# Transformer block with two gated FFNs and an attention and gating mixer

A Trainium2 kernel in Tile, and a series of changes to it. Each change is traced through the code, then its result is given.

The kernel keeps the residual `xres` in SBUF and runs a gated FFN, a mixer and a second gated FFN over it, multiplying most of its fp32 data as high and low F32R halves with three matmuls per product. `gemm` is the plain product, while `gemm_seven` replaces the eight block products of a listed group with seven, using block sums of the activations from `block_sums` and of the weights in `T` and in the loaded tile. Side work such as transposes, block sums and evacuation stages waits in `pending`, and each plain k step runs one entry (in `gemm`, `rate` entries) through `tick()`. `early` returns the stages that move P1, P5, P6 and P7 out of PSUM, and `gemm_seven` puts them at the front of `pending` two plain steps after the last listed group. Tagged pools hand out slots in first-write order, and dependencies between the traced instructions order the engines.

## The inputs

The reference program's inputs, by name, type and shape:

~~~text
x: float32 [1, 256, 2048]
positions: int32 [1, 256]
norm_ffn1: float32 [1, 2048]
ffn1_w_gate: float32 [1, 2048, 5632]
ffn1_w_up: float32 [1, 2048, 5632]
ffn1_w_down: float32 [1, 5632, 2048]
norm_mix: float32 [1, 2048]
w_in: float32 [1, 2048, 10320]
q_norm: float32 [1, 128]
k_norm: float32 [1, 128]
idx_k_norm: float32 [1, 64]
sgu_v_norm: float32 [1, 1024]
sgu_w_s: float32 [1, 8, 128, 128]
sgu_b_s: float32 [1, 8, 128]
w_up_attn: float32 [1, 1024, 2048]
w_up_sgu: float32 [1, 1024, 2048]
w_out: float32 [1, 2048, 2048]
norm_ffn2: float32 [1, 2048]
ffn2_w_gate: float32 [1, 2048, 5632]
ffn2_w_up: float32 [1, 2048, 5632]
ffn2_w_down: float32 [1, 5632, 2048]
~~~

## The kernel

This version passes the check below. Parts that the changes do not touch are left out, as marked.

~~~python
import math
from collections import deque
from contextlib import ExitStack
from functools import partial
import numpy as np
import concourse.bass as bass
import concourse.tile as tile
from concourse import mybir
from concourse.masks import make_identity
from concourse._compat import with_exitstack
F32 = mybir.dt.float32
F32R = mybir.dt.float32r
I32 = mybir.dt.int32
U16 = mybir.dt.uint16
AF = mybir.ActivationFunctionType
ALU = mybir.AluOpType
AX = mybir.AxisListType
P = 128
S = 256
NT = S // P
D = 2048
KD = D // P
FF = 5632
KF = FF // P
H = 8
DH = 128
HI = 16
DI = 64
ATT = H * DH
CHUNK = 64
TOPK = 64
SGU = 1024
G = 8
EPS = 1e-6
NEG = -3.0e38
MARK = -3.4e38
PEN = -1.0e30
MAGIC = 1.5 * 2.0 ** 23
MAGIC_HI = 1.5 * 2.0 ** 35
C_Q, C_K, C_V, C_QI, C_U, C_VS, C_GA, C_GB = 0, 1024, 2048, 3072, 4176, 5200, 6224, 8272
QIK = HI * DI + DI + HI
def inv_freq(rot):
    e = np.arange(0, rot, 2, dtype=np.float32) / np.float32(rot)
    return [float(np.float32(np.float64(500000.0) ** np.float64(-v))) for v in e]
def inv_two_pi_pieces(n, bits):
    digits = 0x28BE60DB9391054A7F09D5F47D4D377036D8A5664F10E410
    total = 192
    out = []
    shift = 2 + bits
    for i in range(n):
        hi = (digits >> (total - shift)) & ((1 << bits) - 1)
        out.append(float(hi) * 2.0 ** (-shift))
        shift += bits
    return out
@with_exitstack
def block_kernel(ctx: ExitStack, tc: tile.TileContext, x, positions, norm_ffn1, ffn1_w_gate, ffn1_w_up,
                 ffn1_w_down, norm_mix, w_in, q_norm, k_norm, idx_k_norm, sgu_v_norm, sgu_w_s, sgu_b_s,
                 w_up_attn, w_up_sgu, w_out, norm_ffn2, ffn2_w_gate, ffn2_w_up, ffn2_w_down, out):
    nc = tc.nc
    const = ctx.enter_context(tc.tile_pool(name="const", bufs=1))
    act = ctx.enter_context(tc.tile_pool(name="act", bufs=1))
    wraw = ctx.enter_context(tc.tile_pool(name="wraw", bufs=3))
    wsp = ctx.enter_context(tc.tile_pool(name="wsp", bufs=4))
    tmp = ctx.enter_context(tc.tile_pool(name="tmp", bufs=8))
    small = ctx.enter_context(tc.tile_pool(name="small", bufs=4))
    psA = ctx.enter_context(tc.tile_pool(name="psA", bufs=6, space=bass.MemoryType.PSUM))
    psT = ctx.enter_context(tc.tile_pool(name="psT", bufs=2, space=bass.MemoryType.PSUM))
    cnt = [0]
    def uid(s):
        cnt[0] += 1
        return f"{s}_{cnt[0]}"
    def ttile(shape=None):
        return tmp.tile(shape or [P, 512], F32, tag="t", name=uid("t"))
    def stile(n):
        return small.tile([P, n], F32, tag=f"s{n}", name=uid("s"))
    def bank(shape=None):
        return psA.tile(shape or [P, 512], F32, tag="acc", name=uid("acc"))
    def trbank(shape):
        return psT.tile(shape, F32, tag="tr", name=uid("tr"))
    pending = deque()
    def later(*stages):
        pending.extend(stages)
    def tick(n=1):
        for _ in range(min(n, len(pending))):
            pending.popleft()()
    def flush():
        tick(len(pending))
    const.tile([P, 152], F32, name="pad")
    xres = act.tile([P, NT, D], F32, tag="xres", name="xres")
    def load_x(kp):
        nc.sync.dma_start(xres[:, :, kp * 256:(kp + 1) * 256],
                          x[0, :, kp * 256:(kp + 1) * 256].rearrange("(t p) c -> p t c", p=P))
    gT = const.tile([P, 3 * KD], F32, name="gT")
    def load_gain(eng, dst, g):
        eng.dma_start(dst, g[0, :].rearrange("(k p) -> k p", p=P))
    gain1 = ttile([KD, P])
    load_gain(nc.sync, gain1, norm_ffn1)
    load_x(0)
    ident = const.tile([P, P], F32, name="ident")
    make_identity(nc, ident)
    ones = const.tile([P, P], F32, name="ones")
    nc.gpsimd.memset(ones, 1.0)
    mhalf = const.tile([P, 8], F32, name="mhalf")
    nc.gpsimd.memset(mhalf, -0.5)
    warm = const.tile([P, 8], F32, name="warm")
    nc.scalar.copy(warm, mhalf)
    def turn_gain(i, g):
        tr = trbank([P, 512])
        nc.tensor.transpose(tr[:, :KD], g, ident[:KD, :KD])
        nc.vector.tensor_copy(gT[:, i * KD:(i + 1) * KD], tr[:, :KD])
    rows = {}
    bT = const.tile([P, G], F32, name="bT")
    gq = const.tile([P, DH], F32, name="gq")
    gk = const.tile([P, DH], F32, name="gk")
    gki = const.tile([P, DI], F32, name="gki")
    def small_loads():
        rows["r"] = r = ttile([KD, 3, P])
        load_gain(nc.gpsimd, r[:, 0, :], norm_mix)
        load_gain(nc.gpsimd, r[:, 1, :], norm_ffn2)
        nc.gpsimd.dma_start(r[:G, 2, :], sgu_b_s[0])
        nc.gpsimd.dma_start(gq, q_norm.to_broadcast([P, DH]))
        nc.gpsimd.dma_start(gk, k_norm.to_broadcast([P, DH]))
        nc.gpsimd.dma_start(gki, idx_k_norm.to_broadcast([P, DI]))
    def small_turns():
        r = rows["r"]
        turn_gain(1, r[:, 0, :])
        turn_gain(2, r[:, 1, :])
        tr = trbank([P, 512])
        nc.tensor.transpose(tr[:, :G], r[:G, 2, :], ident[:G, :G])
        nc.vector.tensor_copy(bT, tr[:, :G])
    NF = 24
    cosA = const.tile([P, NT, 32], F32, name="cosA")
    sinA = const.tile([P, NT, 32], F32, name="sinA")
    cosI = const.tile([P, NT, 16], F32, name="cosI")
    sinI = const.tile([P, NT, 16], F32, name="sinI")
    def rope_tables():
        posi = small.tile([P, NT], I32, tag="posi", bufs=1, name="posi")
# ... lines 138 to 140 left out
        invf = small.tile([P, NF], F32, tag="invf", bufs=1, name="invf")
        for i, v in enumerate(inv_freq(32) + inv_freq(16)):
            nc.gpsimd.memset(invf[:, i:i + 1], v)
        W = NT * NF
        ang = small.tile([P, NT, NF], F32, tag="ang", bufs=1, name="ang")
        for t in range(NT):
            nc.vector.tensor_scalar(ang[:, t, :], invf, posf[:, t:t + 1], None, op0=ALU.mult)
        angr = small.tile([P, W], F32R, tag="angr", bufs=1, name="angr")
        av = ang.rearrange("p t f -> p (t f)")
        nc.vector.tensor_copy(angr, av)
        a2 = small.tile([P, 2, W], F32, tag="a2", bufs=1, name="a2")
        nc.vector.tensor_copy(a2[:, 0, :], angr.bitcast(F32))
        nc.vector.tensor_sub(a2[:, 1, :], av, angr.bitcast(F32))
        NP_ = 5
# ... lines 155 to 171 left out
        sn = small.tile([P, NT, NF], F32, tag="sn", bufs=1, name="sn")
# ... lines 173 to 178 left out
        cs = small.tile([P, NT, NF], F32, tag="cs", bufs=1, name="cs")
# ... lines 180 to 185 left out
    def split_to(hi, lo, src):
        nc.scalar.copy(hi, src)
        nc.vector.tensor_sub(lo, src, hi.bitcast(F32))
    def gemm(xh, xl, nk, load, widths, first=0, rate=1, lead=None, hook=None):
# ... lines 190 to 193 left out
        while k0 < nk:
            kg = min(1 if k0 < first else kmax, nk - k0)
            w = wraw.tile([P, 2048], F32, tag="w", name=uid("w"))
            wv = w[:, :kg * ncol].rearrange("p (k c) -> p k c", k=kg)
            load(k0, kg, wv)
            for kk in range(kg):
# ... lines 200 to 214 left out
                for part in parts:
                    a = offs[part[0]]
                    n = sum(widths[j] for j in part)
                    whi = wsp.tile([P, 1024], F32R, tag="wh", name=uid("wh"))
                    wlo = wsp.tile([P, 1024], F32R, tag="wl", name=uid("wl"))
                    with ExitStack() as order:
                        if lead is not None and k == 0:
                            for ins in lead:
                                order.enter_context(tc.issue_after(getattr(ins, "ins", ins)))
                        split_to(whi[:, :n], wlo[:, :n], wv[:, kk, a:a + n])
                    for j in part:
                        b = offs[j] - a
                        hl[j] = (whi[:, b:b + widths[j]], wlo[:, b:b + widths[j]])
                for t in range(NT):
                    sh = xh(k, t)
                    sl = xl(k, t)
                    for j, wd in enumerate(widths):
                        if k == 0:
                            banks[t][j] = bank()
                        o_ = banks[t][j][:, :wd]
                        whj, wlj = hl[j]
                        nc.tensor.matmul(o_, sh, whj, start=(k == 0), stop=False)
                        nc.tensor.matmul(o_, sl, whj, start=False, stop=False)
                        nc.tensor.matmul(o_, sh, wlj, start=False, stop=(k == nk - 1))
                if hook is not None:
                    hook(k)
                tick(rate)
            k0 += kg
        return banks
    def split_wide(src):
        n = src.shape[-1]
        whi = wsp.tile([P, 1024], F32R, tag="wh", name=uid("wh"))
        wlo = wsp.tile([P, 1024], F32R, tag="wl", name=uid("wl"))
        split_to(whi[:, :n], wlo[:, :n], src)
        return [(whi[:, o:o + 512], wlo[:, o:o + 512]) for o in range(0, n, 512)]
    def gemm_seven(new_T, xs, sums, nk, load, seven, early):
        acc = {}
        total = {}
        np_ = nk // 2
        for name in ("P1", "P5", "P6", "P7"):
            total[name] = len(seven)
        for name in ("P2", "P3", "P4"):
            total[name] = len(seven) + 2 * (np_ - len(seven))
        total["C22"] = 2 * (np_ - len(seven))
        done = {k: 0 for k in total}
        def product(name, st, w):
            (sh, sl), (wh, wl) = st, w
            if name not in acc:
                acc[name] = trbank([P, 512]) if name in ("P2", "P3") else bank()
            first = done[name] == 0
            done[name] += 1
            last = done[name] == total[name]
            nc.tensor.matmul(acc[name], sh, wh, start=first, stop=False)
            nc.tensor.matmul(acc[name], sl, wh, start=False, stop=False)
            nc.tensor.matmul(acc[name], sh, wl, start=False, stop=last)
        left = len(seven)
        wait = None
        for g in range(np_):
            w = wraw.tile([P, 2048], F32, tag="w", name=uid("w"))
            load(2 * g, 2, w.rearrange("p (k c) -> p k c", k=2))
            if g in seven:
                A11, A12, A22 = xs(2 * g, 0), xs(2 * g + 1, 0), xs(2 * g + 1, 1)
                S1, S2, S3, S4 = sums(g)
                T = new_T()
                B11, B12, B21, B22 = (w[:, i * 512:(i + 1) * 512] for i in range(4))
                nc.vector.tensor_sub(T[:, 0:512], B12, B11)
                nc.vector.tensor_sub(B12, B22, B12)
                nc.vector.tensor_add(T[:, 512:1024], B12, B11)
                b11, t3 = split_wide(w[:, 0:1024])
                product("P1", A11, b11)
                product("P7", S3, t3)
                t1, t2 = split_wide(T[:, 0:1024])
                product("P5", S1, t1)
                product("P6", S2, t2)
                b21, b22 = split_wide(w[:, 1024:2048])
                product("P2", A12, b21)
                product("P3", S4, b22)
                nc.vector.tensor_sub(B21, B21, T[:, 512:1024])
                t4, = split_wide(B21)
                product("P4", A22, t4)
                left -= 1
                if left == 0:
                    wait = 2
            else:
                for kk in range(2):
                    k = 2 * g + kk
                    B = split_wide(w[:, kk * 1024:(kk + 1) * 1024])
                    for t, names in enumerate((("P2", "P3"), ("P4", "C22"))):
                        for j, name in enumerate(names):
                            product(name, xs(k, t), B[j])
                    if wait is not None:
                        wait -= 1
                        if wait == 0:
                            pending.extendleft(reversed(early(acc["P1"], acc["P5"], acc["P6"], acc["P7"])))
                    tick()
        return [[acc["P2"], acc["P3"]], [acc["P4"], acc["C22"]]]
    def loader(wap, c0, ncol):
        def load(k0, kg, dst):
            nc.sync.dma_start(dst, wap[k0 * P:(k0 + kg) * P, c0:c0 + ncol].rearrange("(k p) c -> p k c", p=P))
        return load
    def turn(dst, src, join=None):
        n = src.shape[-1] // P
        planes = tmp.tile([P, 2, n * P], U16, tag="t", name=uid("pl"))
        nc.scalar.copy(planes, src.bitcast(U16).rearrange("p (c h) -> p h c", h=2))
        turned = tmp.tile([P, 2, n, P], U16, tag="t", name=uid("tu"))
        nc.sync.dma_start(turned.rearrange("p h j c -> p (h j) c"), planes.rearrange("p h c -> p (h c)"),
                          transpose=True)
        (join or nc.vector.tensor_copy)(dst.bitcast(U16).rearrange("p j (c h) -> p h j c", h=2), turned)
    def turn_split(hi, lo, src):
        full = ttile([P, 4, P])
        turn(full, src)
        split_to(hi, lo, full)
    def rsqrt_mean(dst, ss, n):
        w = dst.shape[-1]
        ms = stile(w)
        nc.vector.tensor_scalar(ms, ss, 1.0 / n, EPS, op0=ALU.mult, op1=ALU.add)
        nc.gpsimd.tensor_tensor(dst, ms, mhalf[:, :w], op=ALU.pow)
    class Normed:
        def __init__(self, gi, scale=False):
            self.scale = scale
            self.gi = gi
            self.h = act.tile([P, KD, S], F32R, tag="xTh", name=uid("xTh"))
            self.l = act.tile([P, KD, S], F32R, tag="xTl", name=uid("xTl"))
            self.ss = small.tile([P, NT, 4], F32, tag="ss", name=uid("ss"))
            self.rstd = small.tile([P, NT], F32, tag="rstd", name=uid("rstd"))
            self.pre = small.tile([P, NT], F32, tag="pre", bufs=2, name=uid("pre"))
            self.undo = small.tile([P, NT], F32, tag="undo", bufs=2, name=uid("undo"))
        def prescale(self, ss, n):
            rsqrt_mean(self.pre, ss, n)
            nc.vector.reciprocal(self.undo, self.pre)
        def scaled(self, kp):
            xs = ttile([P, NT, 256])
            for t in range(NT):
                nc.scalar.activation(xs[:, t, :], xres[:, t, kp * 256:(kp + 1) * 256], AF.Copy,
                                     scale=self.pre[:, t:t + 1])
            return xs
        def pair(self, kp):
            tr = trbank([P, 2, S])
            for j in range(2):
                k = kp * 2 + j
                for t in range(NT):
                    nc.tensor.transpose(tr[:, j, t * P:(t + 1) * P], xres[:, t, k * P:(k + 1) * P], ident)
            return self.split_pair(kp, tr)
        def split_pair(self, kp, tr):
            for j in range(2):
                k = kp * 2 + j
                gc = gT[:, self.gi * KD + k:self.gi * KD + k + 1]
                a = nc.scalar.activation(self.h[:, k, :], tr[:, j, :], AF.Copy, scale=gc)
                v = nc.vector.scalar_tensor_tensor(self.l[:, k, :], tr[:, j, :], gc, self.h[:, k, :].bitcast(F32),
                                               op0=ALU.mult, op1=ALU.subtract)
            return a, v
        def pair_turned(self, kp):
            planes = tmp.tile([P, 2, NT, 256], U16, tag="t", name=uid("pl"))
            turned = tmp.tile([P, 2, NT, 2, P], U16, tag="t", name=uid("tu"))
            full = ttile([P, 2, S])
            src = self.scaled(kp) if self.scale else xres[:, :, kp * 256:(kp + 1) * 256]
            nc.scalar.copy(planes, src.bitcast(U16).rearrange("p t (c h) -> p h t c", h=2))
            nc.sync.dma_start(turned.rearrange("p h t j c -> p (h t j) c"), planes.rearrange("p h t c -> p (h t c)"),
                              transpose=True)
            fv = full.bitcast(U16).rearrange("p j (t c h) -> p h t j c", t=NT, h=2)
            nc.vector.tensor_copy(fv[:, 0], turned[:, 0])
            nc.scalar.copy(fv[:, 1], turned[:, 1])
            self.split_pair(kp, full)
        def stages(self, c):
            out = [lambda: self.pair_turned(2 * c), lambda: self.pair_turned(2 * c + 1)]
            out.insert(0 if c == 0 else 2, lambda: self.squares(c))
            if c == 0 and self.scale:
                out.insert(1, lambda: self.prescale(self.ss[:, :, 0], 512))
            if c == 3:
                out.append(self.finish)
            return out
        def squares(self, c):
            for t in range(NT):
                sq = ttile()
                nc.scalar.activation(sq, xres[:, t, c * 512:(c + 1) * 512], AF.Square,
                                     accum_out=self.ss[:, t, c:c + 1])
        def finish(self):
            s2 = stile(2)
            nc.vector.tensor_reduce(s2, self.ss, AX.X, ALU.add)
            rsqrt_mean(self.rstd, s2, D)
            if self.scale:
                nc.vector.tensor_mul(self.rstd, self.rstd, self.undo)
        def spread(self):
            self.cols = const.tile([P, S], F32, name="cols")
            bk = trbank([P, S])
            for t in range(NT):
                d = ttile([P, P])
                nc.vector.tensor_scalar(d, ident, self.rstd[:, t:t + 1], None, op0=ALU.mult)
                nc.tensor.matmul(bk[:, t * P:(t + 1) * P], ones, d, start=True, stop=True)
            nc.vector.tensor_copy(self.cols, bk)
        def apply(self, kp):
            f = ttile([P, 2, S])
            hv, lv = self.h[:, 2 * kp:2 * kp + 2, :], self.l[:, 2 * kp:2 * kp + 2, :]
            nc.vector.tensor_add(f, hv.bitcast(F32), lv.bitcast(F32))
            nc.vector.tensor_mul(f, f, self.cols[:, None, :].to_broadcast([P, 2, S]))
            split_to(hv, lv, f)
            return f
        def xh(self, k, t):
            return self.h[:, k, t * P:(t + 1) * P]
        def xl(self, k, t):
            return self.l[:, k, t * P:(t + 1) * P]
    def block_sums(hi, lo, A11, A12, A21, A22):
        s_ = ttile([P, 4, P])
        nc.vector.tensor_add(s_[:, 0, :], A21, A22)
        nc.vector.tensor_sub(s_[:, 1, :], s_[:, 0, :], A11)
        nc.vector.tensor_sub(s_[:, 2, :], A11, A21)
        nc.vector.tensor_sub(s_[:, 3, :], A12, s_[:, 1, :])
        split_to(hi, lo, s_)
    XSEVEN = (0, 2, 4)
    PARTS = ((0, 6, (4, 4)), (6, 5, (4, 3)))
    KP = 24
    def ffn(nrm, wg, wu, wd, after_chunk, first=0, lead=None, plain=1):
        with tc.tile_pool(name=uid("ffn"), bufs=1) as pool:
            def new_T():
                return pool.tile([P, 2 * 512], F32, tag="T", bufs=2, name=uid("T"))
            xSh = pool.tile([P, len(XSEVEN), 4, P], F32R, name=uid("xSh"))
            xSl = pool.tile([P, len(XSEVEN), 4, P], F32R, name=uid("xSl"))
            def x_sums(i, f=None):
                k = 2 * XSEVEN[i]
                if f is None:
                    f = ttile([P, 2, S])
                    nc.vector.tensor_add(f, nrm.h[:, k:k + 2, :].bitcast(F32), nrm.l[:, k:k + 2, :].bitcast(F32))
                block_sums(xSh[:, i], xSl[:, i], f[:, 0, 0:P], f[:, 1, 0:P], f[:, 0, P:S], f[:, 1, P:S])
            def xx(k, t):
                return nrm.xh(k, t), nrm.xl(k, t)
            def xsums(g):
                i = XSEVEN.index(g)
                return [(xSh[:, i, c, :], xSl[:, i, c, :]) for c in range(4)]
            def rescale(kp):
                f = nrm.apply(kp)
                if kp in XSEVEN:
                    x_sums(XSEVEN.index(kp), f)
            scale = [[nrm.rstd[:, t:t + 1] for t in range(NT)]]
            if nrm.scale:
                later(*[partial(x_sums, i) for i in range(len(XSEVEN))])
            for f0, nf, nseven in PARTS:
                last_part = f0 + nf == FF // 512
                hTh = pool.tile([P, KP, S], F32R, tag="hTh", name=uid("hTh"))
                hTl = pool.tile([P, KP, S], F32R, tag="hTl", name=uid("hTl"))
                ns = max(nseven)
                hSh = pool.tile([P, ns, 4, P], F32R, tag="hSh", name=uid("hSh"))
                hSl = pool.tile([P, ns, 4, P], F32R, tag="hSl", name=uid("hSl"))
                def turn_chunk(fi, t, hh, fulls, hTh=hTh, hTl=hTl):
                    full = ttile([P, 4, P])
                    turn(full, hh, nc.scalar.copy)
                    split_to(hTh[:, fi * 4:fi * 4 + 4, t * P:(t + 1) * P],
                             hTl[:, fi * 4:fi * 4 + 4, t * P:(t + 1) * P], full)
                    fulls[t] = full
                def sum_chunk(fi, fulls, hSh=hSh, hSl=hSl):
                    f, g = fulls[0], fulls[1]
                    block_sums(hSh[:, fi], hSl[:, fi], f[:, 0, :], f[:, 1, :], g[:, 0, :], g[:, 1, :])
                for fi in range(nf):
                    fc = f0 + fi
                    def load(k0, kg, dst, fc=fc):
                        for i, wap in enumerate((wg, wu)):
                            nc.sync.dma_start(dst[:, :, i * 512:(i + 1) * 512],
                                              wap[k0 * P:(k0 + kg) * P, fc * 512:(fc + 1) * 512].rearrange(
                                                  "(k p) c -> p k c", p=P))
                    fulls = {}
                    if fc < plain:
                        turning = fc == plain - 1 and not nrm.scale
                        behind = 6
                        def hook(k):
                            if k >= behind and (k - behind) % 2 == 1:
                                rescale((k - behind) // 2)
                        b = gemm(nrm.xh, nrm.xl, KD, load, [512, 512], first=first if fc == 0 else 0,
# ... lines 481 to 483 left out
                        if turning:
                            for kp in range((KD - behind) // 2, KD // 2):
                                rescale(kp)
                        for t in range(NT):
                            sg = ttile()
                            nc.scalar.activation(sg, b[t][0], AF.Silu, scale=nrm.rstd[:, t:t + 1])
                            hh = ttile()
                            nc.vector.scalar_tensor_tensor(hh, b[t][1], nrm.rstd[:, t:t + 1], sg,
                                                           op0=ALU.mult, op1=ALU.mult)
                            later(partial(turn_chunk, fi, t, hh, fulls))
                        if turning:
                            scale[0] = [1.0] * NT
                    else:
                        e = pool.tile([P, 4, 512], F32, tag="e", name=uid("e"))
                        def early(P1, P5, P6, P7, e=e):
                            q = {}
                            def one():
                                q["5"] = ttile()
                                nc.scalar.copy(e[:, 0, :], P1)
                                nc.scalar.copy(q["5"], P5)
                            def two():
                                nc.vector.tensor_add(e[:, 1, :], P6, e[:, 0, :])
                            def three():
                                nc.vector.tensor_add(e[:, 2, :], P7, e[:, 1, :])
                            def four():
                                nc.vector.tensor_add(e[:, 1:4:2, :], e[:, 1:3, :],
                                                     q["5"][:, None, :].to_broadcast([P, 2, 512]))
                            return [one, two, three, four]
                        b = gemm_seven(new_T, xx, xsums, KD, load, XSEVEN, early)
                        for t in range(NT):
                            sg = ttile()
                            nc.vector.tensor_add(sg, b[t][0], e[:, 2 * t, :])
                            nc.scalar.activation(sg, sg, AF.Silu, scale=scale[0][t])
                            hh = ttile()
                            nc.vector.tensor_add(hh, b[t][1], e[:, 2 * t + 1, :])
                            nc.vector.scalar_tensor_tensor(hh, hh, scale[0][t], sg, op0=ALU.mult, op1=ALU.mult)
                            later(partial(turn_chunk, fi, t, hh, fulls))
                    if fi < ns:
                        later(partial(sum_chunk, fi, fulls))
                def xs(k, t, hTh=hTh, hTl=hTl):
                    return hTh[:, k, t * P:(t + 1) * P], hTl[:, k, t * P:(t + 1) * P]
                def sums(g, hSh=hSh, hSl=hSl):
                    return [(hSh[:, g // 2, i, :], hSl[:, g // 2, i, :]) for i in range(4)]
                for half in range(2):
                    c0 = half * 1024
                    def early(P1, P5, P6, P7, c0=c0):
                        x0, x1 = xres[:, 0, c0:c0 + 512], xres[:, 0, c0 + 512:c0 + 1024]
                        both = xres[:, 1, c0:c0 + 1024].rearrange("p (j c) -> p j c", j=2)
                        right = xres[:, :, c0 + 512:c0 + 1024]
                        q = {}
                        def one():
                            q["1"], q["5"] = ttile(), ttile()
                            nc.scalar.activation(q["1"], P1, AF.Copy, scale=0.5)
                            nc.scalar.activation(q["5"], P5, AF.Copy, scale=0.5)
                            nc.vector.tensor_add(x0, q["1"], x0)
                        def two():
                            q["2"] = ttile()
                            nc.vector.scalar_tensor_tensor(q["2"], P6, 0.5, q["1"], op0=ALU.mult, op1=ALU.add)
                            nc.vector.tensor_add(x1, q["2"], x1)
                        def three():
                            q["3"] = ttile()
                            nc.vector.scalar_tensor_tensor(q["3"], P7, 0.5, q["2"], op0=ALU.mult, op1=ALU.add)
                        def four():
                            nc.vector.tensor_add(both, both, q["3"][:, None, :].to_broadcast([P, 2, 512]))
                        def five():
                            nc.vector.tensor_add(right, right, q["5"][:, None, :].to_broadcast([P, 2, 512]))
                        return [one, two, three, four, five]
                    b = gemm_seven(new_T, xs, sums, nf * 4, loader(wd[f0 * 512:(f0 + nf) * 512, :], c0, 1024),
                                   [2 * i for i in range(nseven[half])], early)
                    for t in range(NT):
                        for j in range(2):
                            xs_ = xres[:, t, (half * 2 + j) * 512:(half * 2 + j + 1) * 512]
                            nc.vector.scalar_tensor_tensor(xs_, b[t][j], 0.5, xs_, op0=ALU.mult, op1=ALU.add)
                            if last_part and (t == NT - 1 or after_chunk is to_out):
                                after_chunk(half * 2 + j, t)
    n1 = Normed(0)
    turn_gain(0, gain1)
    lead = n1.pair(0)
    def load_pair(kp):
        load_x(kp)
        n1.pair(kp)
    for kp in range(1, KD // 2):
        later(partial(load_pair, kp))
    for c in range(4):
        later(partial(n1.squares, c))
    later(n1.finish, n1.spread, small_loads, rope_tables)
    later(*[lambda: None] * 8, small_turns)
    nm = [None]
    def to_mix(c, t):
        if nm[0] is None:
            nm[0] = Normed(1)
        later(*nm[0].stages(c))
    def to_out(c, t):
        nc.sync.dma_start(out[0, t * P:(t + 1) * P, c * 512:(c + 1) * 512], xres[:, t, c * 512:(c + 1) * 512])
    ffn(n1, ffn1_w_gate[0], ffn1_w_up[0], ffn1_w_down[0], to_mix, first=2, lead=lead, plain=2)
    nm = nm[0]
    win = w_in[0]
    def mixer(pool, after_chunk):
        def mt(tag, shape, dt=F32, name="m"):
            return pool.tile(shape, dt, tag=tag, name=uid(name))
        def rs(t):
            return nm.rstd[:, t:t + 1]
        def rope(v, ct, st, nh, half):
            a = ttile([P, nh, 2 * half])
            b = ttile([P, nh, 2 * half])
            cb = ct[:, None, :].to_broadcast([P, nh, 2 * half])
            nc.vector.tensor_mul(a, v[:, :, 0:2 * half], cb)
            nc.vector.tensor_mul(b[:, :, 0:half], v[:, :, half:2 * half],
                                 st[:, None, 0:half].to_broadcast([P, nh, half]))
            nc.vector.tensor_mul(b[:, :, half:2 * half], v[:, :, 0:half],
                                 st[:, None, half:2 * half].to_broadcast([P, nh, half]))
            nc.vector.tensor_add(v[:, :, 0:2 * half], a, b)
        sgw = mt("J", [P, 2, G, P], name="sgw")
        gsg = sgw[:, 1, :, :].rearrange("p g s -> p (g s)")
        kih = pool.tile([P, 2, S], F32R, name="kih")
        kil = pool.tile([P, 2, S], F32R, name="kil")
        def sgu_weights(gh):
            wsraw = ttile([P, 4, P])
            nc.gpsimd.dma_start(wsraw, sgu_w_s[0, gh * 4:gh * 4 + 4].rearrange("g t s -> t g s"))
            nc.gpsimd.memset(wsraw[0:CHUNK, :, CHUNK:P], 0.0)
            turn(sgw[:, 0, gh * 4:gh * 4 + 4, :], wsraw.rearrange("p g s -> p (g s)"))
        raw = mt("A", [P, NT, 1152], name="qik")
# ... lines 606 to 616 left out
        wis = small.tile([P, NT, HI], F32, tag="wis", bufs=1, name="wis")
        kks = {}
        def ki_norm(t):
# ... lines 620 to 626 left out
            kk = small.tile([P, 2, DI], F32, tag="kk", bufs=2, name=uid("kk"))
# ... lines 628 to 631 left out
        def qi_rope(t):
            rope(raw[:, t, 0:HI * DI].rearrange("p (h d) -> p h d", d=DI), cosI[:, t, :], sinI[:, t, :], HI, 8)
        def ki_transpose(t):
            tr = trbank([P, 4, P])
            nc.tensor.transpose(tr[:, 0, :], kks[t].rearrange("p a d -> p (a d)"), ident)
            for i in range(2):
                r = slice(i * DI, (i + 1) * DI)
                split_to(kih[r, i, t * P:(t + 1) * P], kil[r, i, t * P:(t + 1) * P], tr[r, 0, :])
        def qi_transpose(t, q4):
            turn_split(qih[:, q4 * 4:q4 * 4 + 4, t * P:(t + 1) * P], qil[:, q4 * 4:q4 * 4 + 4, t * P:(t + 1) * P],
                       raw[:, t, q4 * 512:(q4 + 1) * 512])
        bias = [pool.tile([P, S], F32, name=uid("bias")) for _ in range(NT)]
# ... lines 644 to 660 left out
        def top(t, r):
            kn = P * (t + 1)
            sc = bias[t][:, :kn]
            if r == 0:
                nc.vector.memset(sc[0:CHUNK, kn - CHUNK:kn], NEG)
            m8 = stile(8)
            nc.vector.max(m8, sc)
            nc.vector.match_replace(sc, in_to_replace=m8, in_values=sc, imm_value=MARK)
            if r == TOPK // 8 - 1:
                nc.vector.tensor_scalar(sc, sc, MARK, PEN, op0=ALU.not_equal, op1=ALU.mult)
# ... lines 671 to 693 left out
            def norm():
                sq = ttile([P, 4, DH])
                nc.scalar.activation(sq, qs, AF.Square)
                nc.vector.tensor_reduce(s4, sq, AX.X, ALU.add)
                rsqrt_mean(r4, s4, DH)
            def gains():
                for h in range(4):
                    nc.vector.scalar_tensor_tensor(qs[:, h, :], qs[:, h, :], r4[:, h:h + 1], gain,
                                                   op0=ALU.mult, op1=ALU.mult)
                rope(qs, cosA[:, t, :], sinA[:, t, :], 4, 16)
            def transposes():
                turn(dstT[:, j * 4:j * 4 + 4, t * P:(t + 1) * P], qs.rearrange("p h d -> p (h d)"))
# ... lines 706 to 742 left out
            def probs():
                lg = st["lg"]
                rd = stile(2)
                nc.vector.reciprocal(rd, st["den"])
                nc.vector.tensor_mul(lg, lg, rd[:, :, None].to_broadcast([P, 2, kn]))
            def transposes():
                pT = pTs[:, slot, :2 * kn].rearrange("p (j q) -> p j q", q=P)
                turn(pT, st["lg"].rearrange("p i k -> p (i k)"))
                st["pT"] = pT
            def values():
                pv = trbank([P, 2, P])
                for i in range(2):
                    h = 2 * hp + i
                    for kt in range(t + 1):
                        nc.tensor.matmul(pv[:, i, :], v[:, kt, h * DH:(h + 1) * DH], st["pT"][:, i * (t + 1) + kt, :],
                                         start=(kt == 0), stop=(kt == t))
                split_to(yah[:, 2 * hp:2 * hp + 2, t * P:(t + 1) * P], yal[:, 2 * hp:2 * hp + 2, t * P:(t + 1) * P], pv)
# ... lines 760 to 771 left out
        def vs_norm(t):
            for j in range(2):
                sq = ttile()
                nc.scalar.activation(sq, vs[:, t, j * 512:(j + 1) * 512], AF.Square, accum_out=ss2s[t][:, j:j + 1])
            s1 = stile(1)
            nc.vector.tensor_reduce(s1, ss2s[t], AX.X, ALU.add)
            r1 = stile(1)
            rsqrt_mean(r1, s1, SGU)
            nc.vector.scalar_tensor_tensor(vs[:, t, :], vs[:, t, :], r1, gsg, op0=ALU.mult, op1=ALU.mult)
# ... lines 781 to 785 left out
            def mix():
                bk = trbank([P, 4, P])
                for i in range(4):
                    g = j * 4 + i
                    nc.tensor.matmul(bk[:, i, :], sgw[:, 0, g, :], vs[:, t, g * P:(g + 1) * P], start=True, stop=True)
                yb = ttile([P, 4, P])
                for i in range(4):
                    g = j * 4 + i
                    nc.vector.scalar_tensor_tensor(yb[:, i, :], bk[:, i, :], bT[:, g:g + 1],
                                                   u[:, t, g * P:(g + 1) * P], op0=ALU.add, op1=ALU.mult)
                st["yb"] = yb
            def transposes():
                turn_split(ybh[:, j * 4:j * 4 + 4, t * P:(t + 1) * P], ybl[:, j * 4:j * 4 + 4, t * P:(t + 1) * P],
                           st["yb"].rearrange("p g c -> p (g c)"))
# ... lines 800 to 821 left out
        for hf in range(2):
# ... lines 823 to 832 left out
            mth.append(mh)
            mtl.append(ml)
            for t in range(NT):
                for j in range(2):
# ... lines 837 to 839 left out
                    nc.vector.tensor_add(mgt, mg, sga[hf][:, t, j * 512:(j + 1) * 512])
                    later(partial(turn_split, mh[:, j * 4:j * 4 + 4, t * P:(t + 1) * P],
                                  ml[:, j * 4:j * 4 + 4, t * P:(t + 1) * P], mgt))
        for half in range(2):
            b = gemm(lambda k, t: mth[k // 8][:, k % 8, t * P:(t + 1) * P],
                     lambda k, t: mtl[k // 8][:, k % 8, t * P:(t + 1) * P],
                     KD, loader(w_out[0], half * 1024, 1024), [512, 512])
            for t in range(NT):
                for j in range(2):
                    xs = xres[:, t, (half * 2 + j) * 512:(half * 2 + j + 1) * 512]
                    nc.vector.tensor_add(xs, b[t][j], xs)
                    if t == NT - 1:
                        after_chunk(half * 2 + j)
    n2 = [None]
    def to_ffn2(c):
        if n2[0] is None:
            n2[0] = Normed(2, scale=True)
        later(*n2[0].stages(c))
    with tc.tile_pool(name="mix", bufs=1) as pool:
        mixer(pool, to_ffn2)
    n2 = n2[0]
    ffn(n2, ffn2_w_gate[0], ffn2_w_up[0], ffn2_w_down[0], to_out)
_INS = ["x", "positions", "norm_ffn1", "ffn1_w_gate", "ffn1_w_up", "ffn1_w_down", "norm_mix", "w_in", "q_norm",
        "k_norm", "idx_k_norm", "sgu_v_norm", "sgu_w_s", "sgu_b_s", "w_up_attn", "w_up_sgu", "w_out", "norm_ffn2",
        "ffn2_w_gate", "ffn2_w_up", "ffn2_w_down"]
def kernel(**inputs):
    import concourse.bacc as bacc
    from concourse.bass_utils import run_bass_kernel_spmd
    nc = bacc.Bacc("TRN2", target_bir_lowering=False, num_devices=1,
                   dynamic_dma_scratch_size=2048)
    arrays, args = {}, []
    for name in _INS:
        a = np.ascontiguousarray(inputs[name])
        arrays[f"in_{name}"] = a
        args.append(nc.dram_tensor(f"in_{name}", a.shape, mybir.dt.from_np(a.dtype), kind="ExternalInput").ap())
    args.append(nc.dram_tensor("out_0", (1, S, D), F32, kind="ExternalOutput").ap())
    with tile.TileContext(nc, schedule_with_timeline_sim=True) as tc:
        block_kernel(tc, *args)
    r = run_bass_kernel_spmd(nc, [arrays], core_ids=[0])
    return r.results[0]["out_0"]
~~~

## The check

Each version is built for the chip and then run in the instruction-level simulator with its race detector on. The run must end, and the outputs must be finite and agree with the reference within bounds. A version can fail by a data race (a PSUM bank conflict among them), a semaphore race, a deadlock, NaN or inf, wrong values, a read of memory that it has not written, or a refusal by the build. The simulator fills memory that was never written with NaN and refuses most reads of bytes that still belong to an earlier tile. Tile gives a tile its slot at its first write; tiles of one tag take their slots in the order in which the code first writes them, while other ready work may be reordered; a deadlock over slots is found when the kernel is built.

## Change 1, to the kernel above

~~~diff
--- before.py
+++ after.py
@@ -509,7 +509,7 @@
                                 nc.vector.tensor_add(e[:, 1:4:2, :], e[:, 1:3, :],
                                                      q["5"][:, None, :].to_broadcast([P, 2, 512]))
                             return [one, two, three, four]
-                        b = gemm_seven(new_T, xx, xsums, KD, load, XSEVEN, early)
+                        b = gemm_seven(new_T, xx, xsums, KD, load, XSEVEN[:2] if fi < ns else XSEVEN, early)
                         for t in range(NT):
                             sg = ttile()
                             nc.vector.tensor_add(sg, b[t][0], e[:, 2 * t, :])
~~~

The gate/up call of gemm_seven now takes only XSEVEN[:2] for chunks with fi < ns and the full XSEVEN otherwise. Two things are to be checked: whether all four stages of early run before e is read for either list, and whether the counts in total and the xSh/xSl indices from xsums match the products issued when group 4 goes through the plain branch.

The gate/up `early` returns four stages. The last listed group sets `wait = 2`; the second plain k step after it puts the stages at the front of `pending`, its `tick()` runs the first, and every later plain step runs one more. `KD` = 16 makes eight groups. With (0, 2), groups 3 to 7 give ten such steps and nine chances; with (0, 2, 4), groups 5 to 7 give six steps and five chances. Both cover four stages, so `e` is complete when the adds into `sg` and `hh` read it.

With (0, 2), `total` is 2 for P1, P5, P6 and P7, 2 + 2 * 6 = 14 for P2 to P4, and 12 for C22. Two listed groups issue P1 to P7 once each; six plain groups, group 4 among them, issue P2, P3, P4 and C22 twice each. That is 14 and 12, so `stop` falls on the last product. Group 4 reads its operands through `xx`, and `XSEVEN.index(g)` still sends 0 and 2 to entries 0 and 1 of `xSh` and `xSl`. Entry 2 merely goes unread in these chunks.

Verdict: it passes the check.

Result: the version passed the check.

## Change 2, on top of change 1

~~~diff
--- before.py
+++ after.py
@@ -61,7 +61,7 @@
     act = ctx.enter_context(tc.tile_pool(name="act", bufs=1))
     wraw = ctx.enter_context(tc.tile_pool(name="wraw", bufs=3))
     wsp = ctx.enter_context(tc.tile_pool(name="wsp", bufs=4))
-    tmp = ctx.enter_context(tc.tile_pool(name="tmp", bufs=8))
+    tmp = ctx.enter_context(tc.tile_pool(name="tmp", bufs=7))
     small = ctx.enter_context(tc.tile_pool(name="small", bufs=4))
     psA = ctx.enter_context(tc.tile_pool(name="psA", bufs=6, space=bass.MemoryType.PSUM))
     psT = ctx.enter_context(tc.tile_pool(name="psT", bufs=2, space=bass.MemoryType.PSUM))
@@ -98,8 +98,6 @@
     load_x(0)
     ident = const.tile([P, P], F32, name="ident")
     make_identity(nc, ident)
-    ones = const.tile([P, P], F32, name="ones")
-    nc.gpsimd.memset(ones, 1.0)
     mhalf = const.tile([P, 8], F32, name="mhalf")
     nc.gpsimd.memset(mhalf, -0.5)
     warm = const.tile([P, 8], F32, name="warm")
@@ -269,6 +267,7 @@
             nc.tensor.matmul(acc[name], sh, wl, start=False, stop=last)
         left = len(seven)
         wait = None
+        own = deque()
         for g in range(np_):
             w = wraw.tile([P, 2048], F32, tag="w", name=uid("w"))
             load(2 * g, 2, w.rearrange("p (k c) -> p k c", k=2))
@@ -286,6 +285,7 @@
                 t1, t2 = split_wide(T[:, 0:1024])
                 product("P5", S1, t1)
                 product("P6", S2, t2)
+                nc.vector.tensor_sub(T[:, 1024:1536], B21, T[:, 512:1024])
                 b21, b22 = split_wide(w[:, 1024:2048])
                 product("P2", A12, b21)
                 product("P3", S4, b22)
@@ -394,8 +394,10 @@
             rsqrt_mean(self.rstd, s2, D)
             if self.scale:
                 nc.vector.tensor_mul(self.rstd, self.rstd, self.undo)
-        def spread(self):
-            self.cols = const.tile([P, S], F32, name="cols")
+        def spread(self, cols):
+            self.cols = cols
+            ones = ttile([P, P])
+            nc.gpsimd.memset(ones, 1.0)
             bk = trbank([P, S])
             for t in range(NT):
                 d = ttile([P, P])
@@ -420,13 +422,12 @@
         nc.vector.tensor_sub(s_[:, 2, :], A11, A21)
         nc.vector.tensor_sub(s_[:, 3, :], A12, s_[:, 1, :])
         split_to(hi, lo, s_)
-    XSEVEN = (0, 2, 4)
-    PARTS = ((0, 6, (4, 4)), (6, 5, (4, 3)))
+    XSEVEN = (0, 3, 5)
     KP = 24
-    def ffn(nrm, wg, wu, wd, after_chunk, first=0, lead=None, plain=1):
+    def ffn(nrm, wg, wu, wd, after_chunk, parts, first=0, lead=None, plain=1):
         with tc.tile_pool(name=uid("ffn"), bufs=1) as pool:
             def new_T():
-                return pool.tile([P, 2 * 512], F32, tag="T", bufs=2, name=uid("T"))
+                return pool.tile([P, 3 * 512], F32, tag="T", bufs=2, name=uid("T"))
             xSh = pool.tile([P, len(XSEVEN), 4, P], F32R, name=uid("xSh"))
             xSl = pool.tile([P, len(XSEVEN), 4, P], F32R, name=uid("xSl"))
             def x_sums(i, f=None):
@@ -444,10 +445,12 @@
                 f = nrm.apply(kp)
                 if kp in XSEVEN:
                     x_sums(XSEVEN.index(kp), f)
+            if not nrm.scale:
+                nrm.cols = new_T()[:, 0:S]
             scale = [[nrm.rstd[:, t:t + 1] for t in range(NT)]]
             if nrm.scale:
                 later(*[partial(x_sums, i) for i in range(len(XSEVEN))])
-            for f0, nf, nseven in PARTS:
+            for f0, nf, nseven in parts:
                 last_part = f0 + nf == FF // 512
                 hTh = pool.tile([P, KP, S], F32R, tag="hTh", name=uid("hTh"))
                 hTl = pool.tile([P, KP, S], F32R, tag="hTl", name=uid("hTl"))
@@ -566,7 +569,7 @@
         later(partial(load_pair, kp))
     for c in range(4):
         later(partial(n1.squares, c))
-    later(n1.finish, n1.spread, small_loads, rope_tables)
+    later(n1.finish, lambda: n1.spread(n1.cols), small_loads, rope_tables)
     later(*[lambda: None] * 8, small_turns)
     nm = [None]
     def to_mix(c, t):
@@ -575,7 +578,8 @@
         later(*nm[0].stages(c))
     def to_out(c, t):
         nc.sync.dma_start(out[0, t * P:(t + 1) * P, c * 512:(c + 1) * 512], xres[:, t, c * 512:(c + 1) * 512])
-    ffn(n1, ffn1_w_gate[0], ffn1_w_up[0], ffn1_w_down[0], to_mix, first=2, lead=lead, plain=2)
+    ffn(n1, ffn1_w_gate[0], ffn1_w_up[0], ffn1_w_down[0], to_mix, ((0, 6, (4, 4)), (6, 5, (4, 3))),
+        first=2, lead=lead, plain=2)
     nm = nm[0]
     win = w_in[0]
     def mixer(pool, after_chunk):
@@ -858,7 +862,7 @@
     with tc.tile_pool(name="mix", bufs=1) as pool:
         mixer(pool, to_ffn2)
     n2 = n2[0]
-    ffn(n2, ffn2_w_gate[0], ffn2_w_up[0], ffn2_w_down[0], to_out)
+    ffn(n2, ffn2_w_gate[0], ffn2_w_up[0], ffn2_w_down[0], to_out, ((0, 6, (4, 4)), (6, 5, (4, 4))))
 _INS = ["x", "positions", "norm_ffn1", "ffn1_w_gate", "ffn1_w_up", "ffn1_w_down", "norm_mix", "w_in", "q_norm",
         "k_norm", "idx_k_norm", "sgu_v_norm", "sgu_w_s", "sgu_b_s", "w_up_attn", "w_up_sgu", "w_out", "norm_ffn2",
         "ffn2_w_gate", "ffn2_w_up", "ffn2_w_down"]
~~~

The change cuts tmp to seven buffers, widens T and writes its third part, moves ones and cols into tmp and T, sets XSEVEN to (0, 3, 5), and passes parts per ffn. Two things are to be checked: whether every stage of early has run before e is read when group 5 is the last in seven, and whether cols keeps its T slot until the last apply.

In the version it starts from, the gate/up call passes `XSEVEN[:2] if fi < ns else XSEVEN`. Chunks 2 and 3 of the first FFN thus use (0, 3): groups 4 to 7 give eight plain steps, and the four stages run at the second to fifth. Chunk 4 has `fi` = `ns` = 4 and uses (0, 3, 5). Group 5 sets `wait = 2`, and groups 6 and 7 leave four plain steps. The second pushes the stages and runs `one`, the third runs `two`, the fourth `three`. Nothing is put into `own`, so `four` is still in `pending` at the return.

Only `four` writes `e[:, 3, :]`. At t = 1, `nc.vector.tensor_add(hh, b[t][1], e[:, 2 * t + 1, :])` reads it, while the single "e" slot still holds chunk 3's bytes there. A chip would add that stale block.

`cols` is the first tile of tag "T" to be written. Its last reader, `apply(7)`, is traced after chunk 1's `gemm`, before chunk 2 writes any `T`, so its slot stays intact. The read of `e` breaks the version.

Verdict: it reads memory that it has not written, or goes out of bounds.

Result: the version read memory that it had not written, or went out of bounds.

~~~text
RuntimeError: Attempt to read data for sbuf tensor e_307_1695 (id: 292) accessed memory that's potentially conflicting with
  - e_236_1343 (line 500, id: 229)
~~~

## Change 3, to the kernel above

~~~diff
--- before.py
+++ after.py
@@ -420,8 +420,8 @@
         nc.vector.tensor_sub(s_[:, 2, :], A11, A21)
         nc.vector.tensor_sub(s_[:, 3, :], A12, s_[:, 1, :])
         split_to(hi, lo, s_)
-    XSEVEN = (0, 2, 4)
-    PARTS = ((0, 6, (4, 4)), (6, 5, (4, 3)))
+    XSEVEN = (0, 3)
+    PARTS = ((0, 6, (4, 4)), (6, 5, (4, 2)))
     KP = 24
     def ffn(nrm, wg, wu, wd, after_chunk, first=0, lead=None, plain=1):
         with tc.tile_pool(name=uid("ffn"), bufs=1) as pool:
~~~

The change shortens XSEVEN to groups 0 and 3 and lowers the second half of the last part in PARTS from three to two seven-product groups. Two things are to be checked: whether xSh and xSl are filled for both groups before xsums hands them out, and whether total and the stages of early stay in step with the new lists in gemm_seven.

`xSh` and `xSl` now have two entries. In the first FFN `rescale(kp)` calls `x_sums(XSEVEN.index(kp), f)`; `hook` reaches kp 0 to 4 at k = 7, 9, 11, 13 and 15 of chunk `plain - 1`, so groups 0 and 3 are filled before the first `gemm_seven`. In the second FFN, two `x_sums` queue behind the seven stages of column chunks 2 and 3. Nine entries meet the sixteen k steps of chunk 0's `gemm`, each ending in `tick(rate)`. Both entries are written before `xsums` hands them out.

For gate/up, `total` is 2, 2 + 2 * 6 = 14 and 12, matching two listed and six plain groups. Groups 4 to 7 give eight steps after group 3, seven able to run one of the four stages. In the last part, `nf * 4` = 20 makes ten groups. The list [0, 2] gives 2, 18 and 16, and groups 3 to 9 give fourteen steps for five stages. The list [0, 2, 4, 6] keeps six steps, five of them able, for five stages. `ns` stays 4, so `hSh` and `hSl` keep every entry that `sums` indexes.

Verdict: it passes the check.

Result: the version passed the check.

## Change 4, on top of change 3

~~~diff
--- before.py
+++ after.py
@@ -247,7 +247,7 @@
         wlo = wsp.tile([P, 1024], F32R, tag="wl", name=uid("wl"))
         split_to(whi[:, :n], wlo[:, :n], src)
         return [(whi[:, o:o + 512], wlo[:, o:o + 512]) for o in range(0, n, 512)]
-    def gemm_seven(new_T, xs, sums, nk, load, seven, early):
+    def gemm_seven(new_T, xs, sums, nk, load, seven, early, by_bank=0):
         acc = {}
         total = {}
         np_ = nk // 2
@@ -269,6 +269,7 @@
             nc.tensor.matmul(acc[name], sh, wl, start=False, stop=last)
         left = len(seven)
         wait = None
+        held = []
         for g in range(np_):
             w = wraw.tile([P, 2048], F32, tag="w", name=uid("w"))
             load(2 * g, 2, w.rearrange("p (k c) -> p k c", k=2))
@@ -286,11 +287,11 @@
                 t1, t2 = split_wide(T[:, 0:1024])
                 product("P5", S1, t1)
                 product("P6", S2, t2)
+                nc.vector.tensor_sub(T[:, 1024:1536], B21, T[:, 512:1024])
                 b21, b22 = split_wide(w[:, 1024:2048])
                 product("P2", A12, b21)
                 product("P3", S4, b22)
-                nc.vector.tensor_sub(B21, B21, T[:, 512:1024])
-                t4, = split_wide(B21)
+                t4, = split_wide(T[:, 1024:1536])
                 product("P4", A22, t4)
                 left -= 1
                 if left == 0:
@@ -299,6 +300,9 @@
                 for kk in range(2):
                     k = 2 * g + kk
                     B = split_wide(w[:, kk * 1024:(kk + 1) * 1024])
+                    if k >= nk - by_bank:
+                        held.append((k, B))
+                        continue
                     for t, names in enumerate((("P2", "P3"), ("P4", "C22"))):
                         for j, name in enumerate(names):
                             product(name, xs(k, t), B[j])
@@ -307,6 +311,10 @@
                         if wait == 0:
                             pending.extendleft(reversed(early(acc["P1"], acc["P5"], acc["P6"], acc["P7"])))
                     tick()
+        for t, names in enumerate((("P2", "P3"), ("P4", "C22"))):
+            for j, name in enumerate(names):
+                for k, B in held:
+                    product(name, xs(k, t), B[j])
         return [[acc["P2"], acc["P3"]], [acc["P4"], acc["C22"]]]
     def loader(wap, c0, ncol):
         def load(k0, kg, dst):
@@ -426,7 +434,7 @@
     def ffn(nrm, wg, wu, wd, after_chunk, first=0, lead=None, plain=1):
         with tc.tile_pool(name=uid("ffn"), bufs=1) as pool:
             def new_T():
-                return pool.tile([P, 2 * 512], F32, tag="T", bufs=2, name=uid("T"))
+                return pool.tile([P, 3 * 512], F32, tag="T", bufs=2, name=uid("T"))
             xSh = pool.tile([P, len(XSEVEN), 4, P], F32R, name=uid("xSh"))
             xSl = pool.tile([P, len(XSEVEN), 4, P], F32R, name=uid("xSl"))
             def x_sums(i, f=None):
@@ -549,7 +557,8 @@
                             nc.vector.tensor_add(right, right, q["5"][:, None, :].to_broadcast([P, 2, 512]))
                         return [one, two, three, four, five]
                     b = gemm_seven(new_T, xs, sums, nf * 4, loader(wd[f0 * 512:(f0 + nf) * 512, :], c0, 1024),
-                                   [2 * i for i in range(nseven[half])], early)
+                                   [2 * i for i in range(nseven[half])], early,
+                                   by_bank=4 if last_part and after_chunk is to_out else 0)
                     for t in range(NT):
                         for j in range(2):
                             xs_ = xres[:, t, (half * 2 + j) * 512:(half * 2 + j + 1) * 512]
@@ -559,6 +568,9 @@
     n1 = Normed(0)
     turn_gain(0, gain1)
     lead = n1.pair(0)
+    wb = trbank([P, 2, S])
+    for i in range(10):
+        nc.tensor.matmul(wb[:, i % 2, :], n1.h[:, 0, 0:P], n1.h[:, i % 2, :], start=True, stop=True)
     def load_pair(kp):
         load_x(kp)
         n1.pair(kp)
~~~

The change moves t4's source into a wider T, defers the last four k steps of ffn2's final down products through held, and adds ten matmuls into wb. Two things are to be checked: whether every stage of early updates xres before to_out sends it, and whether the four splits kept in held fit the wh and wl buffers.

The down call's `early` returns five stages. In the second FFN's last part `nk` is 20, the first half lists [0, 2, 4, 6], and `by_bank` is 4. Group 6 sets `wait = 2`. Step k = 14 lowers it to 1; step k = 15 lowers it to 0, pushes the stages, and its `tick()` runs `one`. Steps 16 to 19 take `continue`, which stands above both the `wait` code and `tick()`, so `two` to `five` stay in `pending`.

After the held products, the loop adds `b[t][j]` to `xres` and `to_out` sends each block. Columns 512 to 1023 of the first 128 rows then lack `q["2"]` and `q["5"]`; the other 128 rows lack `q["3"]` across the half and `q["5"]` in columns 512 to 1023. The missing stages are traced in the second half's plain steps, so their writes follow the DMA's reads.

Each held split takes one "wh" and one "wl" slot; four splits meet `bufs=4`, and no other split follows in that call. The ten matmuls into `wb` are never read. `out` therefore holds finite but incomplete sums.

Verdict: it gives wrong values.

Result: the version gave wrong values.

~~~text
output 0 (1, 256, 2048): relative error 2.836e-01 (under 2e-2 is asked for); farthest at (0, 66, 566): 41.945308685302734 for -14.41502571105957
~~~

## Change 5, on top of change 1

~~~diff
--- before.py
+++ after.py
@@ -61,7 +61,7 @@
     act = ctx.enter_context(tc.tile_pool(name="act", bufs=1))
     wraw = ctx.enter_context(tc.tile_pool(name="wraw", bufs=3))
     wsp = ctx.enter_context(tc.tile_pool(name="wsp", bufs=4))
-    tmp = ctx.enter_context(tc.tile_pool(name="tmp", bufs=8))
+    tmp = ctx.enter_context(tc.tile_pool(name="tmp", bufs=7))
     small = ctx.enter_context(tc.tile_pool(name="small", bufs=4))
     psA = ctx.enter_context(tc.tile_pool(name="psA", bufs=6, space=bass.MemoryType.PSUM))
     psT = ctx.enter_context(tc.tile_pool(name="psT", bufs=2, space=bass.MemoryType.PSUM))
@@ -98,8 +98,6 @@
     load_x(0)
     ident = const.tile([P, P], F32, name="ident")
     make_identity(nc, ident)
-    ones = const.tile([P, P], F32, name="ones")
-    nc.gpsimd.memset(ones, 1.0)
     mhalf = const.tile([P, 8], F32, name="mhalf")
     nc.gpsimd.memset(mhalf, -0.5)
     warm = const.tile([P, 8], F32, name="warm")
@@ -269,6 +267,7 @@
             nc.tensor.matmul(acc[name], sh, wl, start=False, stop=last)
         left = len(seven)
         wait = None
+        own = deque()
         for g in range(np_):
             w = wraw.tile([P, 2048], F32, tag="w", name=uid("w"))
             load(2 * g, 2, w.rearrange("p (k c) -> p k c", k=2))
@@ -286,11 +285,11 @@
                 t1, t2 = split_wide(T[:, 0:1024])
                 product("P5", S1, t1)
                 product("P6", S2, t2)
+                nc.vector.tensor_sub(T[:, 1024:1536], B21, T[:, 512:1024])
                 b21, b22 = split_wide(w[:, 1024:2048])
                 product("P2", A12, b21)
                 product("P3", S4, b22)
-                nc.vector.tensor_sub(B21, B21, T[:, 512:1024])
-                t4, = split_wide(B21)
+                t4, = split_wide(T[:, 1024:1536])
                 product("P4", A22, t4)
                 left -= 1
                 if left == 0:
@@ -394,8 +393,10 @@
             rsqrt_mean(self.rstd, s2, D)
             if self.scale:
                 nc.vector.tensor_mul(self.rstd, self.rstd, self.undo)
-        def spread(self):
-            self.cols = const.tile([P, S], F32, name="cols")
+        def spread(self, cols):
+            self.cols = cols
+            ones = ttile([P, P])
+            nc.gpsimd.memset(ones, 1.0)
             bk = trbank([P, S])
             for t in range(NT):
                 d = ttile([P, P])
@@ -420,13 +421,12 @@
         nc.vector.tensor_sub(s_[:, 2, :], A11, A21)
         nc.vector.tensor_sub(s_[:, 3, :], A12, s_[:, 1, :])
         split_to(hi, lo, s_)
-    XSEVEN = (0, 2, 4)
-    PARTS = ((0, 6, (4, 4)), (6, 5, (4, 3)))
+    XSEVEN = (0, 3, 5)
     KP = 24
-    def ffn(nrm, wg, wu, wd, after_chunk, first=0, lead=None, plain=1):
+    def ffn(nrm, wg, wu, wd, after_chunk, parts, first=0, lead=None, plain=1):
         with tc.tile_pool(name=uid("ffn"), bufs=1) as pool:
             def new_T():
-                return pool.tile([P, 2 * 512], F32, tag="T", bufs=2, name=uid("T"))
+                return pool.tile([P, 3 * 512], F32, tag="T", bufs=2, name=uid("T"))
             xSh = pool.tile([P, len(XSEVEN), 4, P], F32R, name=uid("xSh"))
             xSl = pool.tile([P, len(XSEVEN), 4, P], F32R, name=uid("xSl"))
             def x_sums(i, f=None):
@@ -444,10 +444,12 @@
                 f = nrm.apply(kp)
                 if kp in XSEVEN:
                     x_sums(XSEVEN.index(kp), f)
+            if not nrm.scale:
+                nrm.cols = new_T()[:, 0:S]
             scale = [[nrm.rstd[:, t:t + 1] for t in range(NT)]]
             if nrm.scale:
                 later(*[partial(x_sums, i) for i in range(len(XSEVEN))])
-            for f0, nf, nseven in PARTS:
+            for f0, nf, nseven in parts:
                 last_part = f0 + nf == FF // 512
                 hTh = pool.tile([P, KP, S], F32R, tag="hTh", name=uid("hTh"))
                 hTl = pool.tile([P, KP, S], F32R, tag="hTl", name=uid("hTl"))
@@ -566,7 +568,7 @@
         later(partial(load_pair, kp))
     for c in range(4):
         later(partial(n1.squares, c))
-    later(n1.finish, n1.spread, small_loads, rope_tables)
+    later(n1.finish, lambda: n1.spread(n1.cols), small_loads, rope_tables)
     later(*[lambda: None] * 8, small_turns)
     nm = [None]
     def to_mix(c, t):
@@ -575,7 +577,8 @@
         later(*nm[0].stages(c))
     def to_out(c, t):
         nc.sync.dma_start(out[0, t * P:(t + 1) * P, c * 512:(c + 1) * 512], xres[:, t, c * 512:(c + 1) * 512])
-    ffn(n1, ffn1_w_gate[0], ffn1_w_up[0], ffn1_w_down[0], to_mix, first=2, lead=lead, plain=2)
+    ffn(n1, ffn1_w_gate[0], ffn1_w_up[0], ffn1_w_down[0], to_mix, ((0, 6, (4, 4)), (6, 5, (4, 3))),
+        first=2, lead=lead, plain=2)
     nm = nm[0]
     win = w_in[0]
     def mixer(pool, after_chunk):
@@ -858,7 +861,7 @@
     with tc.tile_pool(name="mix", bufs=1) as pool:
         mixer(pool, to_ffn2)
     n2 = n2[0]
-    ffn(n2, ffn2_w_gate[0], ffn2_w_up[0], ffn2_w_down[0], to_out)
+    ffn(n2, ffn2_w_gate[0], ffn2_w_up[0], ffn2_w_down[0], to_out, ((0, 6, (4, 4)), (6, 5, (4, 4))))
 _INS = ["x", "positions", "norm_ffn1", "ffn1_w_gate", "ffn1_w_up", "ffn1_w_down", "norm_mix", "w_in", "q_norm",
         "k_norm", "idx_k_norm", "sgu_v_norm", "sgu_w_s", "sgu_b_s", "w_up_attn", "w_up_sgu", "w_out", "norm_ffn2",
         "ffn2_w_gate", "ffn2_w_up", "ffn2_w_down"]
~~~

The change computes t4's source in a wider T, cuts tmp to seven buffers, moves ones and cols into tmp and T, sets XSEVEN to (0, 3, 5), and passes parts per ffn. Two things are to be checked: whether cols stays intact in its T slot until the last apply, and whether all stages of early complete before e is read when group 5 ends seven.

`nrm.cols = new_T()[:, 0:S]` makes `cols` the first tile of tag "T" to be written, by `spread`. Its readers are the eight `apply` calls: kp 0 to 4 through `hook` and 5 to 7 in the loop after chunk 1's `gemm`. The first `T` of `gemm_seven` belongs to chunk 2 and has the second of two slots to take; any `T` that takes the slot of `cols` waits for the release of `cols`, whose last reader is already traced. `cols` stays intact.

Chunks 2 and 3 have `fi < ns` and list (0, 3), so eight plain steps follow group 3 and all four stages run. Chunk 4 lists (0, 3, 5). After group 5 come groups 6 and 7, four plain steps: the first lowers `wait` to 1, the second pushes the stages and runs `one`, the third runs `two`, the fourth `three`. `own` is created and never filled, so `four` remains in `pending` at the return.

`four` is the sole writer of `e[:, 3, :]`. At t = 1 the add into `hh` reads it, and the one "e" slot still carries chunk 3's bytes there. A chip would add those stale values.

Verdict: it reads memory that it has not written, or goes out of bounds.

Result: the version read memory that it had not written, or went out of bounds.

~~~text
RuntimeError: Attempt to read data for sbuf tensor e_307_1691 (id: 292) accessed memory that's potentially conflicting with
  - e_236_1341 (line 499, id: 229)
~~~

## Change 6, on top of change 1

~~~diff
--- before.py
+++ after.py
@@ -61,7 +61,7 @@
     act = ctx.enter_context(tc.tile_pool(name="act", bufs=1))
     wraw = ctx.enter_context(tc.tile_pool(name="wraw", bufs=3))
     wsp = ctx.enter_context(tc.tile_pool(name="wsp", bufs=4))
-    tmp = ctx.enter_context(tc.tile_pool(name="tmp", bufs=8))
+    tmp = ctx.enter_context(tc.tile_pool(name="tmp", bufs=7))
     small = ctx.enter_context(tc.tile_pool(name="small", bufs=4))
     psA = ctx.enter_context(tc.tile_pool(name="psA", bufs=6, space=bass.MemoryType.PSUM))
     psT = ctx.enter_context(tc.tile_pool(name="psT", bufs=2, space=bass.MemoryType.PSUM))
@@ -98,8 +98,6 @@
     load_x(0)
     ident = const.tile([P, P], F32, name="ident")
     make_identity(nc, ident)
-    ones = const.tile([P, P], F32, name="ones")
-    nc.gpsimd.memset(ones, 1.0)
     mhalf = const.tile([P, 8], F32, name="mhalf")
     nc.gpsimd.memset(mhalf, -0.5)
     warm = const.tile([P, 8], F32, name="warm")
@@ -269,6 +267,7 @@
             nc.tensor.matmul(acc[name], sh, wl, start=False, stop=last)
         left = len(seven)
         wait = None
+        own = deque()
         for g in range(np_):
             w = wraw.tile([P, 2048], F32, tag="w", name=uid("w"))
             load(2 * g, 2, w.rearrange("p (k c) -> p k c", k=2))
@@ -289,8 +288,7 @@
                 b21, b22 = split_wide(w[:, 1024:2048])
                 product("P2", A12, b21)
                 product("P3", S4, b22)
-                nc.vector.tensor_sub(B21, B21, T[:, 512:1024])
-                t4, = split_wide(B21)
+                t4, = split_wide(T[:, 1024:1536])
                 product("P4", A22, t4)
                 left -= 1
                 if left == 0:
@@ -305,8 +303,13 @@
                     if wait is not None:
                         wait -= 1
                         if wait == 0:
-                            pending.extendleft(reversed(early(acc["P1"], acc["P5"], acc["P6"], acc["P7"])))
-                    tick()
+                            own.extend(early(acc["P1"], acc["P5"], acc["P6"], acc["P7"]))
+                    if own:
+                        own.popleft()()
+                    else:
+                        tick()
+        while own:
+            own.popleft()()
         return [[acc["P2"], acc["P3"]], [acc["P4"], acc["C22"]]]
     def loader(wap, c0, ncol):
         def load(k0, kg, dst):
@@ -394,8 +397,10 @@
             rsqrt_mean(self.rstd, s2, D)
             if self.scale:
                 nc.vector.tensor_mul(self.rstd, self.rstd, self.undo)
-        def spread(self):
-            self.cols = const.tile([P, S], F32, name="cols")
+        def spread(self, cols):
+            self.cols = cols
+            ones = ttile([P, P])
+            nc.gpsimd.memset(ones, 1.0)
             bk = trbank([P, S])
             for t in range(NT):
                 d = ttile([P, P])
@@ -420,13 +425,12 @@
         nc.vector.tensor_sub(s_[:, 2, :], A11, A21)
         nc.vector.tensor_sub(s_[:, 3, :], A12, s_[:, 1, :])
         split_to(hi, lo, s_)
-    XSEVEN = (0, 2, 4)
-    PARTS = ((0, 6, (4, 4)), (6, 5, (4, 3)))
+    XSEVEN = (0, 3, 5)
     KP = 24
-    def ffn(nrm, wg, wu, wd, after_chunk, first=0, lead=None, plain=1):
+    def ffn(nrm, wg, wu, wd, after_chunk, parts, first=0, lead=None, plain=1):
         with tc.tile_pool(name=uid("ffn"), bufs=1) as pool:
             def new_T():
-                return pool.tile([P, 2 * 512], F32, tag="T", bufs=2, name=uid("T"))
+                return pool.tile([P, 3 * 512], F32, tag="T", bufs=2, name=uid("T"))
             xSh = pool.tile([P, len(XSEVEN), 4, P], F32R, name=uid("xSh"))
             xSl = pool.tile([P, len(XSEVEN), 4, P], F32R, name=uid("xSl"))
             def x_sums(i, f=None):
@@ -444,10 +448,12 @@
                 f = nrm.apply(kp)
                 if kp in XSEVEN:
                     x_sums(XSEVEN.index(kp), f)
+            if not nrm.scale:
+                nrm.cols = new_T()[:, 0:S]
             scale = [[nrm.rstd[:, t:t + 1] for t in range(NT)]]
             if nrm.scale:
                 later(*[partial(x_sums, i) for i in range(len(XSEVEN))])
-            for f0, nf, nseven in PARTS:
+            for f0, nf, nseven in parts:
                 last_part = f0 + nf == FF // 512
                 hTh = pool.tile([P, KP, S], F32R, tag="hTh", name=uid("hTh"))
                 hTl = pool.tile([P, KP, S], F32R, tag="hTl", name=uid("hTl"))
@@ -566,7 +572,7 @@
         later(partial(load_pair, kp))
     for c in range(4):
         later(partial(n1.squares, c))
-    later(n1.finish, n1.spread, small_loads, rope_tables)
+    later(n1.finish, lambda: n1.spread(n1.cols), small_loads, rope_tables)
     later(*[lambda: None] * 8, small_turns)
     nm = [None]
     def to_mix(c, t):
@@ -575,7 +581,8 @@
         later(*nm[0].stages(c))
     def to_out(c, t):
         nc.sync.dma_start(out[0, t * P:(t + 1) * P, c * 512:(c + 1) * 512], xres[:, t, c * 512:(c + 1) * 512])
-    ffn(n1, ffn1_w_gate[0], ffn1_w_up[0], ffn1_w_down[0], to_mix, first=2, lead=lead, plain=2)
+    ffn(n1, ffn1_w_gate[0], ffn1_w_up[0], ffn1_w_down[0], to_mix, ((0, 6, (4, 4)), (6, 5, (4, 3))),
+        first=2, lead=lead, plain=2)
     nm = nm[0]
     win = w_in[0]
     def mixer(pool, after_chunk):
@@ -858,7 +865,7 @@
     with tc.tile_pool(name="mix", bufs=1) as pool:
         mixer(pool, to_ffn2)
     n2 = n2[0]
-    ffn(n2, ffn2_w_gate[0], ffn2_w_up[0], ffn2_w_down[0], to_out)
+    ffn(n2, ffn2_w_gate[0], ffn2_w_up[0], ffn2_w_down[0], to_out, ((0, 6, (4, 4)), (6, 5, (4, 4))))
 _INS = ["x", "positions", "norm_ffn1", "ffn1_w_gate", "ffn1_w_up", "ffn1_w_down", "norm_mix", "w_in", "q_norm",
         "k_norm", "idx_k_norm", "sgu_v_norm", "sgu_w_s", "sgu_b_s", "w_up_attn", "w_up_sgu", "w_out", "norm_ffn2",
         "ffn2_w_gate", "ffn2_w_up", "ffn2_w_down"]
~~~

The change runs early through own, splits t4 from a wider T, cuts tmp to seven buffers, moves ones and cols, sets XSEVEN to (0, 3, 5), and passes parts per ffn. Two things are to be checked: whether own finishes every stage of early before e is read, and whether T[:, 1024:1536] holds B21 minus T[:, 512:1024] when split_wide reads it.

`own.extend(early(...))` runs at the second plain step after the last listed group, and each plain step from then on, until `own` is empty, takes `own.popleft()()`. With (0, 3), groups 4 to 7 leave seven such chances for four stages. With (0, 3, 5) three stages run in the loop and `while own:` runs the fourth. Both happen before `return`, so `e` is complete when `sg` and `hh` are formed.

`T` is now `[P, 3 * 512]`. In a listed group `tensor_sub` writes `T[:, 0:512]` and `tensor_add` writes `T[:, 512:1024]`. The old in-place `nc.vector.tensor_sub(B21, B21, T[:, 512:1024])` is deleted, and no line writes columns 1024 to 1535. The other user of tag "T", `cols`, covers only columns 0 to 255 of its own tile.

The first `gemm_seven` is chunk 2 of the first FFN. In its group 0, `split_wide(T[:, 1024:1536])` calls `split_to`, whose `nc.scalar.copy(hi, src)` reads 512 columns that nothing has filled. On a chip P4 would multiply whatever bytes lay there, so the fault is real beyond the simulator's rule.

Verdict: it reads memory that it has not written, or goes out of bounds.

Result: the version read memory that it had not written, or went out of bounds.

~~~text
RuntimeError: Attempt to read data for sbuf tensor T_167_995 (id: 168) accessed memory that's uninitialized
~~~

## Change 7, on top of change 3

~~~diff
--- before.py
+++ after.py
@@ -286,11 +286,11 @@
                 t1, t2 = split_wide(T[:, 0:1024])
                 product("P5", S1, t1)
                 product("P6", S2, t2)
+                nc.vector.tensor_sub(T[:, 1024:1536], B21, T[:, 512:1024])
                 b21, b22 = split_wide(w[:, 1024:2048])
                 product("P2", A12, b21)
                 product("P3", S4, b22)
-                nc.vector.tensor_sub(B21, B21, T[:, 512:1024])
-                t4, = split_wide(B21)
+                t4, = split_wide(T[:, 1024:1536])
                 product("P4", A22, t4)
                 left -= 1
                 if left == 0:
@@ -426,7 +426,7 @@
     def ffn(nrm, wg, wu, wd, after_chunk, first=0, lead=None, plain=1):
         with tc.tile_pool(name=uid("ffn"), bufs=1) as pool:
             def new_T():
-                return pool.tile([P, 2 * 512], F32, tag="T", bufs=2, name=uid("T"))
+                return pool.tile([P, 3 * 512], F32, tag="T", bufs=2, name=uid("T"))
             xSh = pool.tile([P, len(XSEVEN), 4, P], F32R, name=uid("xSh"))
             xSl = pool.tile([P, len(XSEVEN), 4, P], F32R, name=uid("xSl"))
             def x_sums(i, f=None):
~~~

The change writes the source of t4 into a new third part of T, before B21 is split, instead of overwriting B21 in place. Two things are to be checked: whether T[:, 1024:1536] receives the same difference that product P4 took before, and whether the two wider T buffers fit in SBUF beside the other tiles of the ffn pool.

`B21` is `w[:, 1024:1536]` as loaded; of the four blocks only `B12` is overwritten before the new line. `T[:, 512:1024]` is written once, by `tensor_add`, and `split_wide(T[:, 0:1024])` only reads it. The new `tensor_sub` therefore subtracts the same two operands as the deleted in-place one, into a region that no other line of the group writes. `split_wide(T[:, 1024:1536])` is traced after that write and depends on it. `B21` now stays as loaded, and its other reader, `split_wide(w[:, 1024:2048])`, wants exactly that. P4 gets the same difference and P2 the same block.

A `T` slot grows from 4096 to 6144 bytes per partition, so two slots add 4096. The version it starts from has two groups in `XSEVEN` where the kernel above has three; each group costs 4 * 128 * 4 = 2048 bytes in `xSh` and again in `xSl`, so 4096 bytes are already free. The pool is 12288 + 8192 + 49152 + 16384 + 8192 = 94208 bytes, equal to the passing kernel's 8192 + 12288 + 49152 + 16384 + 8192. With every other pool unchanged, it fits.

Verdict: it passes the check.

Result: the version passed the check.
